# A change to a kernel

A Trainium2 kernel in raw Bass. Each change is traced through the code before it is run; then its result is given, and at the end why.

## The inputs

From the reference program:

~~~python
D_MODEL = 1024
BATCH = 1
SEQ = 1024
DEPTH = 1
EPS = 1e-6
A_WIDTH = 768
A_GROUPS = 4
A_GROUP_DIM = A_WIDTH // A_GROUPS
CHUNK = 128
B_PATTERNS = ((128, 1), (512, 4), (2048, 16))
B_GROUPS = len(B_PATTERNS)
B_HEADS_PER_GROUP = 4
B_HEADS = B_GROUPS * B_HEADS_PER_GROUP
B_HEAD_DIM = 64
B_QKV_WIDTH = B_HEADS * B_HEAD_DIM
B_OUT_WIDTH = B_HEADS_PER_GROUP * B_HEAD_DIM
BLOCK = 128
MEM_LEN = 256
M_HEADS = 4
M_HEAD_DIM = 128
M_WIDTH = M_HEADS * M_HEAD_DIM
N_BRANCHES = 3
REL_BUCKETS = 32
REL_MAX_DISTANCE = 2048
IN_SIZES = (A_WIDTH, A_WIDTH, A_WIDTH,
            B_QKV_WIDTH, B_QKV_WIDTH, B_QKV_WIDTH, B_OUT_WIDTH,
            M_WIDTH, M_WIDTH,
            N_BRANCHES * D_MODEL)
IN_TOTAL = sum(IN_SIZES)
_first_inputs = first_inputs
_narrow_inputs = first_inputs
SSM_GROUP = 16
SSM_GROUPS = D_MODEL // 64
SSM_WIDTH = SSM_GROUPS * SSM_GROUP
SSM_STATE = 64
DIFF_HEADS = D_MODEL // 256
DIFF_HEAD_DIM = 64
SWA_Q_HEADS = D_MODEL // 256
WINDOW = 128
def setup_inputs(seed=0):
    out = dict(first_inputs(seed))
    for name, value in second_inputs(seed + 1).items():
        if name != "x":
            out[name + "_2"] = value
    return out
def setup_inputs(seed=0):
    import zlib
    import numpy as np
    out = dict(_drawn_inputs(seed))
    spreads = {}
    factors = {'norm_gain_2': 4.228,
     'ssm_lam_re_2': 64.0,
     'ssm_lam_im_2': 13.908,
     'ssm_log_step_2': 4.008,
     'ssm_b_re_2': 3.707,
     'ssm_b_im_2': 34.595,
     'ssm_c_re_2': 3.7,
     'ssm_c_im_2': 30.508,
     'ssm_d_2': 3.159,
     'glu_w_2': 3.814,
     'glu_b_2': 8.0,
     'diff_subln_2': 8.0,
     'swa_sinks_2': 64.0}
    for name, (base, spread) in spreads.items():
        noise = np.random.default_rng([zlib.crc32(name.encode()), seed]).standard_normal(out[name].shape)
        drawn = base * np.exp(spread * noise) if base else spread * noise
        out[name] = __import__('jax').numpy.asarray(drawn.astype(out[name].dtype))
    for name, factor in factors.items():
        out[name] = (out[name] * factor).astype(out[name].dtype)
    return out
~~~

## The kernel

This version passes the check below. Parts that the changes do not touch are left out, as marked.

~~~python
import math
from contextlib import ExitStack
from dataclasses import dataclass
import numpy as np
import concourse.bass as bass
from concourse import mybir
ALU = mybir.AluOpType
ACT = mybir.ActivationFunctionType
AX_X = mybir.AxisListType.X
F32 = mybir.dt.float32
I32 = mybir.dt.int32
F32R = mybir.dt.float32r
P = 128
D = 1024
S = 1024
KT = D // P
TT = S // P
HALF = 512
EPS = 1e-6
HEAD_AT = (0, 2, 1, 3)
MEM = 256
A_WIDTH = 768
M_WIDTH = 512
SSM_GROUPS = 16
LAM_INIT = 0.8 - 0.6 * math.exp(0.0)
class Core:
    def __init__(self, nc, stack):
        self.nc, self.stack = nc, stack
        self.psum = stack.enter_context(nc.psum_tensor("psum", [P, 8, HALF], F32))
        self.names, self.sems = 0, []
    def sb(self, stack, name, shape, dt=F32):
        self.names += 1
        return stack.enter_context(self.nc.sbuf_tensor(f"{name}_{self.names}", shape, dt))
    def here(self):
        return -(-self.nc.sbuf_base // 32) * 32
    def over(self, name, shape, at, dt=F32):
        self.names += 1
        return self.nc.alloc_sbuf_tensor_at(f"{name}_{self.names}", shape, dt, offset=at)
    def sem(self, name):
        self.names += 1
        self.sems.append(self.nc.alloc_semaphore(f"{name}_{self.names}"))
        return self.sems[-1]
    def clear_semaphores(self, keep=()):
        self.nc.clear_and_free_semaphores([s for s in self.sems if s not in keep])
        self.nc.all_engine_barrier()
        self.sems = list(keep)
def bank(core, first, count=2):
    return core.psum[:, first:first + count, :].rearrange("p a b -> p (a b)")
HI, LO = 0, 1
PASSES = ((LO, HI), (HI, LO), (HI, HI))
def product(pe, out, lhs, rhs, tiles, depth=KT):
    for k in tiles:
        for n, (a, b) in enumerate(PASSES):
            last = pe.matmul(out, lhs(a, k), rhs(b, k), start=(k == 0 and n == 0),
                             stop=(k == depth - 1 and n == 2))
    return last
class Beside:
    def sync(self, sp, t):
        pass
# ... lines 60 to 65 stand in the diff
    def tensor_before(self, pe, s):
        pass
    def scalar_start(self, act):
        pass
    def vector_start(self, dve):
        pass
    def tensor(self, pe, t):
        pass
    def scalar(self, act, t):
        pass
    def vector(self, dve, t):
        pass
    def vector_end(self, dve):
        pass
    def tensor_end(self, pe):
        pass
    def tensor_mid(self, pe, s):
        pass
    def scalar_mid(self, act, s):
        pass
    def vector_mid(self, dve, s):
        pass
    def scalar_early(self, act, s):
        pass
    def vector_early(self, dve, s):
        pass
    def scalar_end(self, act):
        pass
    def gpsimd(self, pool):
        pass
class SplitTiles:
    def __init__(self, core, stack, tiles, double=(), shares=None):
        self.tiles, self.double = tiles, double
        self.n = sum(n for n, _ in tiles)
        self.raw = shares.raw if shares else core.sb(stack, "w_raw", [P, KT, P])
        self.parts = shares.parts if shares else core.sb(stack, "w_parts", [P, 2, 2, KT, P], F32R)
        self.loaded = core.sem("w_loaded")
        self.high = core.sem("w_high")
        self.low = core.sem("w_low")
        self.ahead, self.begun = False, 0
    def load_tile(self, sp, view):
        if isinstance(view, list):
            for m, part in enumerate(view):
                sp.dma_start(self.raw[:, :, 64 * m:64 * m + 64], part).then_inc(self.loaded, 16)
        else:
            sp.dma_start(self.raw[:, :, :], view).then_inc(self.loaded, 16)
    def split_high(self, act, i, u):
        extra = 0
        if isinstance(i, int):
            extra = sum(1 for j in range(2 * i + u + 1) if j in self.double)
        act.wait_ge(self.loaded, 16 * (2 * i + (u + 1 + extra)))
        act.copy(self.parts[:, u, HI, :, :], self.raw[:, :, :]).then_inc(self.high, 1)
# ... lines 118 to 132 left out
    def __init__(self, core, stack, weights, ncols, at=None, early=None):
# ... lines 134 to 140 left out
        self.loaded = [core.sem("w_loaded") for _ in range(2)]
# ... lines 142 to 191 left out
class Tile:
# ... lines 193 to 198 left out
    def extra(self, pe, run, s):
        pass
    def after(self, pe, run, s):
        pass
    def scalar(self, act, run, s):
        pass
    def scalar_end(self, act, run, s):
        pass
    def vector(self, dve, run, s):
        pass
class MapTile(Tile):
    def __init__(self, view, func, dst, wait=None, scale=1.0, order=lambda a: a, **more):
        super().__init__(view, **more)
        self.func, self.dst, self.wait, self.scale, self.order = func, dst, wait, scale, order
    def scalar(self, act, run, s):
        slot = run.slots[s]
        wait = self.wait and self.wait(slot.h)
# ... lines 216 to 229 left out
class HeadTile(Tile):
    def __init__(self, view, dst, col, same, scale, wait=None, order=lambda a: a, **more):
        super().__init__(view, **more)
        self.dst, self.col, self.same, self.scale, self.wait, self.order = dst, col, same, scale, wait, order
# ... lines 234 to 245 left out
    def scalar_end(self, act, run, s):
# ... lines 247 to 250 left out
            act.wait_ge(run.free[slot.bank], slot.prior + 1)
        act.activation(run.rs[:, q % 2, 0:self.width], bank(run.core, run.sum_banks[q % 2], 1)[:, 0:self.width],
                       ACT.Sqrt, bias=run.eps, scale=self.scale).then_inc(run.rooted, 1)
    def vector(self, dve, run, s):
        slot = run.slots[s]
        q = run.heads.index(s)
        rs = run.rs[:, q % 2, 0:self.width]
        if self.wait:
            dve.wait_ge(*self.wait)
        dve.wait_ge(run.rooted, q + 1)
        dve.reciprocal(rs, rs).then_inc(run.inverted, 1)
        dve.wait_ge(run.inverted, q + 1)
        dve.scalar_tensor_tensor(out=self.dst(slot.h), in0=self.order(run.out(s)), scalar=self.col,
                                 in1=self.order(rs), op0=ALU.mult, op1=ALU.mult).then_inc(run.free[slot.bank], 1)
@dataclass
class Slot:
    n: int
    h: int
    bank: int
    prior: int
    last: bool
class Dense:
    def __init__(self, core, w, src, tiles, beside=(), heads=None, eps=None, ahead=None, crossed=False):
        self.ahead = ahead
        self.core, self.w, self.src, self.tiles, self.beside, self.eps = core, w, src, tiles, beside, eps
        self.slots, uses = [], {}
        places = [(n, h) for n, tile in enumerate(tiles) for h in range(tile.halves)]
        if crossed:
            places[0:4] = [(0, 0), (1, 0), (0, 1), (1, 1)]
        for n, h in places:
            b = tiles[n].banks[n % 2][h]
            self.slots.append(Slot(n, h, b, uses.get(b, 0), h == tiles[n].halves - 1))
            uses[b] = uses.get(b, 0) + 1
        self.gates = [s for s, slot in enumerate(self.slots) if isinstance(tiles[slot.n], GateTile)]
        self.heads = [s for s, slot in enumerate(self.slots) if isinstance(tiles[slot.n], HeadTile)]
        self.made, self.mapped = core.sem("dense_made"), core.sem("dense_mapped")
        self.free = {b: core.sem(f"dense_free{b}") for b in uses}
        if heads:
            self.sq, self.rs, self.sum_banks = heads
            self.squared, self.summed, self.rooted, self.inverted = (
                core.sem("heads_" + n) for n in ("squared", "summed", "rooted", "inverted"))
    def first_slot(self, n):
        return next(s for s, slot in enumerate(self.slots) if slot.n == n)
    def out(self, s):
        slot = self.slots[s]
        return bank(self.core, slot.bank, 1)[:, 0:self.tiles[slot.n].width]
    def sync(self, sp):
        w, N = self.w, len(self.tiles)
        for work in self.beside:
            work.sync_start(sp)
        for n in range(min(3, N)):
            if n:
# ... lines 303 to 311 stand in the diff
            if slot.last and slot.n + 3 < N:
                sp.wait_ge(w.low, slot.n + 3)
                w.load_tile(sp, self.tiles[slot.n + 3].view)
        if self.ahead:
            sp.wait_ge(w.low, N)
            self.ahead.ahead_load(sp)
        for work in self.beside:
            work.sync_end(sp)
    def tensor(self, pe):
        for work in self.beside:
            work.tensor_start(pe)
        for s, slot in enumerate(self.slots):
            tile = self.tiles[slot.n]
            for work in self.beside:
                work.tensor_before(pe, s)
            src = self.src if tile.src is None else tile.src
            if slot.h == 0:
                pe.wait_ge(self.w.low, slot.n + 1)
                if tile.needs:
                    pe.wait_ge(*tile.needs)
            if slot.prior:
                pe.wait_ge(self.free[slot.bank], slot.prior)
            rhs = lambda part, k: src[:, part, k, tile.half(slot.h)]
            product(pe, self.out(s), self.w.lhs(slot.n % 2), rhs, range(1))
            if s:
                self.tiles[self.slots[s - 1].n].after(pe, self, s - 1)
            product(pe, self.out(s), self.w.lhs(slot.n % 2), rhs, range(1, KT // 2))
            for work in self.beside:
                work.tensor_mid(pe, s)
            last = product(pe, self.out(s), self.w.lhs(slot.n % 2), rhs, range(KT // 2, KT))
            (tile.extra(pe, self, s) or last).then_inc(self.made, 1)
            for work in self.beside:
                work.tensor(pe, s)
        tile.after(pe, self, s)
        for work in self.beside:
            work.tensor_end(pe)
    def scalar(self, act):
        w = self.w
        for work in self.beside:
            work.scalar_start(act)
        for n in range(w.begun, min(2, len(self.tiles))):
            w.split_high(act, n // 2, n % 2)
        for s, slot in enumerate(self.slots):
            tile = self.tiles[slot.n]
            for work in self.beside:
                work.scalar_mid(act, s)
            for work in self.beside:
                work.scalar_early(act, s)
            act.wait_ge(self.made, s + 1)
            tile.scalar(act, self, s)
            if slot.last and slot.n + 2 < len(self.tiles):
                w.split_high(act, slot.n // 2 + 1, slot.n % 2)
            for work in self.beside:
# ... lines 365 to 368 left out
        for work in self.beside:
            work.scalar_end(act)
    def vector(self, dve):
        w = self.w
        for work in self.beside:
            work.vector_start(dve)
        for n in range(w.begun, min(2, len(self.tiles))):
            w.split_low(dve, n // 2, n % 2)
        for s, slot in enumerate(self.slots):
            for work in self.beside:
                work.vector_mid(dve, s)
            for work in self.beside:
# ... lines 381 to 384 left out
            for work in self.beside:
# ... lines 386 to 388 left out
        for work in self.beside:
            work.vector_end(dve)
    def gpsimd(self, pool):
        for work in self.beside:
            work.gpsimd(pool)
def run_dense(core, run):
    with core.nc.Block(no_gpsimd_drain=True) as block:
# ... lines 396 to 400 left out
class FirstNorm(Beside):
    MIXED = (3, 7)
    def __init__(self, core, w, const_dram, cols_dram, const, cols, src, x, whole, unused, stat, gain, dst):
        self.core, self.w, self.const_dram, self.cols_dram, self.const, self.cols = (
            core, w, const_dram, cols_dram, const, cols)
# ... lines 406 to 421 left out
    def sync_start(self, sp):
        sp.dma_start(self.x[:, 0, :], self.src[0]).then_inc(self.x_loaded[0], 16)
        sp.dma_start(self.const[:, :], self.const_dram).then_inc(self.const_loaded, 16)
        sp.dma_start(self.cols[:, :], self.cols_dram).then_inc(self.const_loaded, 16)
        sp.dma_start(self.x[:, 1, :], self.src[1]).then_inc(self.x_loaded[1], 16)
    def sync(self, sp, s):
        if s == -1:
            for t in range(2, TT):
                sp.dma_start(self.x[:, t, :], self.src[t]).then_inc(self.x_loaded[t], 16)
    def root(self, act, t):
# ... lines 432 to 439 left out
        act.activation(self.std[:, t:t + 1], self.ssq[:, t:t + 1], ACT.Sqrt, bias=self.eps,
# ... lines 441 to 444 left out
    def scalar_start(self, act):
        act.wait_ge(self.primed, 1)
        act.activation(self.std[:, 0:1], self.ssq[:, 0:1], ACT.Sqrt).then_inc(self.primed, 1)
        act.wait_ge(self.primed, 2)
        self.root(act, 0)
        self.root(act, 1)
        self.root(act, 2)
        self.split(act, 0)
        self.w.split_high(act, 0, 0)
        self.root(act, 3)
        self.split(act, 1)
        self.root(act, 4)
        self.split(act, 2)
        self.split(act, 3)
        self.root(act, 5)
        self.w.split_high(act, 0, 1)
        self.root(act, 6)
        self.split(act, 4)
        self.root(act, 7)
        for t in range(5, TT):
            self.split(act, t)
# ... lines 466 to 491 left out
    def vector_start(self, dve):
        dve.memset(self.ssq[:, 0:1], 1.0).then_inc(self.primed, 1)
        for t in range(TT):
            self.scale(dve, t)
            if t == 1:
                dve.wait_ge(self.const_loaded, 32)
            if t >= 1:
                self.move(dve, t - 1)
            if t == 2:
                self.w.split_low(dve, 0, 0)
            if t == 4:
                self.split_low(dve, 3)
            if t == 6:
                self.w.split_low(dve, 0, 1)
        self.move(dve, TT - 1)
        self.split_low(dve, TT - 1)
        for name, factor in (("bqk", 64 ** -0.5), ("mq", 128 ** -0.5)):
            a, b = COL[name][0], COL[name][0] + (6 if name == "bqk" else 4)
            dve.tensor_scalar(self.cols[:, a:b], self.cols[:, a:b], factor, None, ALU.mult).then_inc(self.factored, 1)
# ... lines 511 to 535 left out
        self.core, self.rel, self.onehot_dram, self.scratch, self.back = core, rel, onehot_dram, scratch, back
# ... lines 537 to 539 left out
        self.rows = room[0:4, 6:8, :].rearrange("p a b -> p (a b)")[:, 0:1152].rearrange("p (g x) -> p g x", g=3)
        self.loaded, self.made, self.copied, self.saved, self.spread, self.tabled = (
            core.sem("bias_" + n) for n in ("loaded", "made", "copied", "saved", "spread", "tabled"))
    def sync(self, sp, s):
        if s == 2:
            sp.dma_start(self.hot, self.onehot_dram).then_inc(self.loaded, 16)
            sp.dma_start(self.rb, self.rel).then_inc(self.loaded, 16)
        if s == 8:
            sp.wait_ge(self.copied, 3)
            sp.dma_start(self.scratch.rearrange("g h x -> h g x"), self.rows).then_inc(self.saved, 16)
        if s == 10:
            sp.wait_ge(self.saved, 16)
            for g in range(3):
                width = 256 if g < 2 else P
                src = bass.AP(self.scratch.tensor, g * 4 * 384, [[1, P], [384, 4], [1, width]])
                sp.dma_start(self.back[:, 4 * g:4 * g + 4, 0:width], src).then_inc(self.spread, 16)
# ... lines 556 to 575 left out
        self.core, self.vT, self.v, self.ident, self.needs = core, vT, v, ident, needs
# ... lines 577 to 580 left out
        self.run, self.tiles = run, tiles
# ... lines 582 to 616 left out
class Attention(Beside):
    def __init__(self, core, stack, units, ident, p, pT, s_banks, t_bank, o_banks, first=0, needs=(),
                 lag=1):
        self.lag, self.ring = lag, len(p)
        self.core, self.units, self.ident, self.p, self.pT = core, units, ident, p, pT
# ... lines 622 to 645 left out
        d, before = self.units[u], len(self.s_banks)
# ... lines 647 to 667 left out
        d, before = self.units[u], len(self.o_banks)
# ... lines 669 to 695 left out
    def maxima(self, dve, u):
# ... lines 697 to 702 left out
        if d["bias"] is None:
            self.step(dve, dve.tensor_reduce(m, self.S_(u)[:, :, 0:d["width"]], AX_X, ALU.max))
        else:
            for h in range(4):
                last = dve.tensor_tensor_reduce(
                    self.p[u % ring][:, h, 0:d["width"]], self.S_(u)[:, h, 0:d["width"]], d["bias"][h],
# ... lines 709 to 756 left out
    def exps(self, act, u):
# ... lines 758 to 765 left out
        for h in range(4):
            into = self.p[u % self.ring][:, h, 0:d["width"]]
            src = self.S_(u)[:, h, 0:d["width"]] if d["bias"] is None else into
            last = act.activation(into, src, ACT.Exp, bias=self.negative[:, s, h:h + 1], accum_out=sums[:, h:h + 1])
        last.then_inc(self.exped, 1)
def stage_attention(core, units, ident, room, ahead=None):
    with ExitStack() as stack:
        p, pT = room
        work = Attention(core, stack, units, ident, p, pT, (0, 2), 4, (6, 7), lag=2)
        with core.nc.Block(no_gpsimd_drain=True) as block:
# ... lines 776 to 807 left out
def window_units(qkT, v, oT, table, table16, maxima, sums):
    units = []
    for g in range(3):
        for t in range(TT):
            before = (g == 0 and t > 0) or (g == 1 and t % 2 == 1)
            width = 256 if before else 128
            q, k, bias = [], [], []
            for h in HEAD_AT:
# ... lines 816 to 818 left out
                bias.append(table16[:, h, :] if g == 2 else table[:, 4 * g + h, 256 - width:256])
# ... lines 820 to 830 left out
            elif g == 1:
# ... lines 832 to 836 left out
            units.append(dict(width=width, q=q, k=k, bias=bias, sink=None, values=values, out=out,
                              store=(dst, view), keep=(maxima[:, at:at + 4], sums[:, at:at + 4])))
    return units
class Join(Beside):
    PLACES = 12 * P + 12
    def __init__(self, core, places_dram, sel_dram, maxima, sums, oT, ybT, ident, room):
        self.core, self.places_dram, self.sel_dram, self.ident = core, places_dram, sel_dram, ident
# ... lines 844 to 862 left out
    def sync(self, sp, s):
        if s == -1:
            sp.dma_start(self.places, self.places_dram).then_inc(self.loaded, 16)
            sp.dma_start(self.sel.rearrange("p t a f -> p (t a f)"), self.sel_dram).then_inc(self.loaded, 16)
# ... lines 867 to 903 left out
    def weights(self, dve):
# ... lines 905 to 923 left out
        wide = top.unsqueeze(1).to_broadcast([32, 3, P])
# ... lines 925 to 928 left out
        dve.tensor_tensor(m, m, wide, ALU.subtract).then_inc(self.topped, 1)
# ... lines 930 to 935 left out
        dve.tensor_tensor(m, m, wide, ALU.mult).then_inc(self.ready, 1)
# ... lines 937 to 940 left out
class MemNorm(Beside):
    def __init__(self, core, first, src, gain, memT, ident, eps, room, stat):
        self.core, self.first, self.src, self.gain, self.ident, self.eps = core, first, src, gain, ident, eps
# ... lines 944 to 951 left out
    def sync(self, sp, s):
        t = self.at(s, 0)
        if t is not None:
            if t:
                sp.wait_ge(self.turned, t)
            sp.dma_start(self.x, self.src[t]).then_inc(self.loaded, 16)
    def scalar(self, act, s):
        t = self.at(s, 1)
        if t is not None:
# ... lines 961 to 965 left out
            act.activation(self.root[:, t:t + 1], self.ssq[:, t:t + 1], ACT.Sqrt, bias=self.eps,
# ... lines 967 to 1000 left out
        self.core, self.mvT, self.mv, self.ident, self.free = core, mvT, mv, ident, free
# ... lines 1002 to 1021 left out
        self.core, self.ring, self.dst, self.ident, self.at, self.shared = core, ring, dst, ident, at, None
# ... lines 1023 to 1057 left out
class MergeTile(Tile):
    def __init__(self, view, b, j, col, work):
        super().__init__(view)
        self.b, self.j, self.col, self.work = b, j, col, work
    def extra(self, pe, run, s):
        return self.work.project(pe, run, s, self)
    def scalar(self, act, run, s):
        slot, work = run.slots[s], self.work
        if s >= 2:
            act.wait_ge(work.merged, s - 1)
        act.activation(work.gate[:, slot.h, :], run.out(s), ACT.Sigmoid,
                       bias=self.col).then_inc(run.free[slot.bank], 1)
    def vector(self, dve, run, s):
        slot, work = run.slots[s], self.work
        gate = work.gate[:, slot.h, :]
        into = work.mergedT[:, self.j, self.half(slot.h)]
        dve.wait_ge(run.free[slot.bank], slot.prior + 1)
        if work.order[0] == self.b:
            dve.tensor_tensor(into, bank(run.core, 2 + slot.h, 1), gate, ALU.mult).then_inc(work.merged, 1)
        else:
            work.steps += 1
            dve.tensor_tensor(gate, bank(run.core, 2 + slot.h, 1), gate, ALU.mult).then_inc(work.gated, 1)
            dve.wait_ge(work.gated, work.steps)
            dve.tensor_tensor(into, into, gate, ALU.add).then_inc(work.merged, 1)
class Projections(Beside):
    def __init__(self, core, order, depth, views, ys, low, high, raw, parts, gate, mergedT, split_at, needs):
        self.core, self.order, self.depth, self.views, self.ys, self.low, self.high = (
            core, order, depth, views, ys, low, high)
        self.raw, self.parts, self.gate, self.mergedT, self.split_at, self.needs = (
            raw, parts, gate, mergedT, split_at, needs)
        self.rows = [(b, k) for b in order for k in range(depth[b])]
        self.tiles = [(b, j) for b in order for j in range(KT)]
        self.steps = 0
        self.wp_loaded, self.wp_high, self.wp_low, self.y_high, self.y_low, self.merged, self.gated = (
            core.sem("merge_" + n) for n in ("wp_loaded", "wp_high", "wp_low", "y_high", "y_low", "merged", "gated"))
    def load(self, sp, n):
        b, j = self.tiles[n]
        if n:
            sp.wait_ge(self.wp_low, n)
        sp.dma_start(self.raw[b], self.views[b](j)).then_inc(self.wp_loaded, 16)
    def wp_split_high(self, act, n):
        b, j = self.tiles[n]
        act.wait_ge(self.wp_loaded, 16 * n + 16)
        act.copy(self.parts[b][:, HI, :, :], self.raw[b]).then_inc(self.wp_high, 1)
    def wp_split_low(self, dve, n):
        b, j = self.tiles[n]
        dve.wait_ge(self.wp_high, n + 1)
        dve.tensor_tensor(self.parts[b][:, LO, :, :], self.raw[b], self.parts[b][:, HI, :, :].bitcast(F32),
                          ALU.subtract).then_inc(self.wp_low, 1)
    def y_split_high(self, act, r):
        b, k = self.rows[r]
        act.copy(self.high[b][k], self.ys[b][:, k, :]).then_inc(self.y_high, 1)
    def y_split_low(self, dve, r):
        b, k = self.rows[r]
# ... lines 1112 to 1139 stand in the diff
    def vector(self, dve, s):
        if s % 2 and s // 2 + 1 < len(self.tiles):
            self.wp_split_low(dve, s // 2 + 1)
    def project(self, pe, run, s, tile):
        b, h = tile.b, s % 2
        if h == 0:
            pe.wait_ge(self.wp_low, s // 2 + 1)
        if s >= 2:
            pe.wait_ge(self.merged, s - 1)
        out = bank(self.core, 2 + h, 1)
        cols = slice(h * HALF, (h + 1) * HALF)
        first = self.rows.index((b, 0))
        rhs = lambda part, k: (self.low[b][:, k, cols], self.high[b][k][:, cols])[part == HI]
        for k in range(self.depth[b]):
            if tile.j == 0 and h == 0:
                pe.wait_ge(self.y_low, first + k + 1)
            last = product(pe, out, lambda part, k: self.parts[b][:, part, k, :], rhs, [k], depth=self.depth[b])
        return last
class SpatialValues(Beside):
    def __init__(self, core, vv, rows, spatial_dram, bias_dram, room, wide, stat, yaT, eps):
        self.core, self.vv, self.rows, self.spatial_dram, self.bias_dram = core, vv, rows, spatial_dram, bias_dram
        self.wide, self.yaT, self.eps = wide, yaT, eps
        self.held = room[:, 0:768].rearrange("p (c t) -> p c t", c=6)
        self.wT = room[:, 768:1280].rearrange("p (g t) -> p g t", g=4)
        self.bias = room[:, 1280:2048].rearrange("p (c t) -> p c t", c=6)
        self.part, self.ssq, self.root = stat[:, 0:2], stat[:, 2:4], stat[:, 4:6]
        self.steps = 0
        self.loaded, self.masked, self.mapped, self.squared, self.rooted, self.done, self.chain, self.made, \
            self.added = (core.sem("spatial_" + n) for n in (
                "loaded", "masked", "mapped", "squared", "rooted", "done", "chain", "made", "added"))
        self.finished = core.sem("spatial_finished")
    def mixed(self):
        return bank(self.core, 4)[:, 0:768].rearrange("p (c t) -> p c t", c=6)
    def step(self, dve, ins):
# ... lines 1174 to 1184 stand in the diff
                           pattern=[[0, 4], [1, P]], channel_multiplier=-1).then_inc(self.masked, 1)
    def scalar_early(self, act, s):
        if 1 <= s <= TT:
            t = s - 1
            act.wait_ge(self.squared, t + 1)
            act.activation(self.root[:, t % 2:t % 2 + 1], self.ssq[:, t % 2:t % 2 + 1], ACT.Sqrt,
                           bias=self.eps, scale=1 / A_WIDTH).then_inc(self.rooted, 1)
        if s < TT:
            if s >= 2:
                act.wait_ge(self.done, s - 1)
            act.activation(self.vv[:, s, :], self.vv[:, s, :], ACT.Gelu,
                           accum_out=self.part[:, s % 2:s % 2 + 1]).then_inc(self.mapped, 1)
    def vector_early(self, dve, s):
        if 1 <= s <= TT:
            t = s - 1
            x, root = self.vv[:, t, :], self.root[:, t % 2:t % 2 + 1]
            if t == 0:
                dve.wait_ge(self.loaded, 48)
            dve.wait_ge(self.rooted, t + 1)
            self.step(dve, dve.reciprocal(root, root))
            self.step(dve, dve.scalar_tensor_tensor(out=x, in0=x, scalar=root, in1=self.wide[:, 0, :],
                                                    op0=ALU.mult, op1=ALU.mult))
            dve.tensor_tensor(x, x, self.wide[:, 1, :], ALU.add).then_inc(self.done, 1)
        if s < TT:
            x, mean = self.vv[:, s, :], self.part[:, s % 2:s % 2 + 1]
            dve.wait_ge(self.mapped, s + 1)
            self.step(dve, dve.tensor_scalar(mean, mean, 1 / A_WIDTH, None, ALU.mult))
            self.step(dve, dve.tensor_scalar(x, x, mean, None, ALU.subtract))
            dve.tensor_tensor_reduce(bank(self.core, 6)[:, 0:A_WIDTH], x, x, 1.0, 0.0, ALU.mult, ALU.add,
                                     self.ssq[:, s % 2:s % 2 + 1]).then_inc(self.squared, 1)
        if 3 <= s < TT + 3:
            t = s - 3
            y = self.yaT[:, :, t * P:(t + 1) * P]
            dve.wait_ge(self.made, t + 1)
            if t:
                dve.wait_ge(self.finished, t)
            dve.tensor_tensor(self.held, self.mixed(), self.bias, ALU.add).then_inc(self.added, 1)
            dve.wait_ge(self.added, t + 1)
            dve.tensor_tensor(y, y, self.held, ALU.mult).then_inc(self.finished, 1)
    def tensor(self, pe, s):
        if 2 <= s < TT + 2:
            t = s - 2
            pe.wait_ge(self.done, t + 1)
            if t == 0:
                pe.wait_ge(self.masked, 1)
            else:
                pe.wait_ge(self.added, t)
            for c in range(6):
                for rows in ([slice(0, 64), slice(64, 128)] if c in (1, 4) else [slice(0, 128)]):
                    first = c * P + rows.start
                    last = pe.matmul(self.mixed()[rows, c, :], self.vv[:, t, first:first + rows.stop - rows.start],
                                     self.wT[:, first // 192, :], start=True, stop=True)
            last.then_inc(self.made, 1)
def stage_output(core, yT, weights, base_tile, gate_dram, dst, final):
    nc = core.nc
    with ExitStack() as stack:
# ... lines 1241 to 1266 left out
        with nc.Block(no_gpsimd_drain=True) as block:
# ... lines 1268 to 1300 left out
            def _(act):
# ... lines 1302 to 1305 left out
                def root(t):
# ... lines 1307 to 1312 left out
                    act.activation(stat[:, 1, t:t + 1], stat[:, 0, t:t + 1], ACT.Sqrt, bias=eps[:, 0:1],
# ... lines 1314 to 1364 left out
        self.core, self.cond_cols, self.ada, self.ada_b, self.gate_b = core, cond_cols, ada, ada_b, gate_b
# ... lines 1366 to 1370 left out
        self.loaded = [core.sem("ada_loaded") for _ in range(2)]
# ... lines 1372 to 1376 left out
    def sync(self, sp, s):
        if s == -1:
            sp.dma_start(self.cond, self.cond_cols).then_inc(self.cond_loaded, 16)
            sp.dma_start(self.gate, self.gate_b).then_inc(self.cond_loaded, 16)
        for m in self.parts(s):
            k, q = divmod(m, 4)
            if m >= 2:
                sp.wait_ge(self.weighed, m - 1)
            sp.dma_start(self.w[:, m % 2, :], self.ada[:, k, q * self.PART:(q + 1) * self.PART])\
              .then_inc(self.loaded[m % 2], 16)
        if s == self.SUM_AT + 2:
            sp.wait_ge(self.final, 2)
            sp.dma_start(self.gate_dram, self.gate).then_inc(self.saved, 16)
# ... lines 1390 to 1433 left out
class SsmMatrices(Beside):
    SAVE_AT = 30
    def __init__(self, core, stack, prm_dram, bc_dram, const, kept, phase, d_cols, room, room_free):
        N = SSM_GROUPS
# ... lines 1438 to 1451 left out
        self.loaded, self.chain, self.finished, self.saved = (
            core.sem("ssm_" + n) for n in ("loaded", "chain", "finished", "saved"))
    def sync(self, sp, t):
        if t == -1:
            for into, there in self.inputs:
                sp.dma_start(into[:], there).then_inc(self.loaded, 16)
        if t == self.SAVE_AT:
            sp.wait_ge(self.finished, 1)
            for there, made in self.kept:
                sp.dma_start(there, made[:, :, :]).then_inc(self.saved, 16)
    def sync_end(self, sp):
        sp.wait_ge(self.saved, 16 * len(self.kept))
    def gpsimd(self, pool):
        G, M_out, c_stack, prm, bc, tiny, whole, pre, pim, mats, tmp, phase, d_cols = self.memory
        chain, loaded, finished, sign, N = self.chain, self.loaded, self.finished, self.sign, SSM_GROUPS
# ... lines 1467 to 1561 left out
        wide = lambda v: v.unsqueeze(2).to_broadcast([P, N, N])
# ... lines 1563 to 1565 left out
        tt(B, b1, wide(fr), ALU.mult)
        tt(tmp[:, :, :], b2, wide(fi), ALU.mult)
        tt(B, B, tmp[:, :, :], ALU.add)
        tt(iB, b2, wide(fr), ALU.mult)
        tt(tmp[:, :, :], b1, wide(fi), ALU.mult)
# ... lines 1571 to 1574 left out
        def mix(out, r, i, x, y):
            tt(out, x, wide(r), ALU.mult)
            tt(tmp[:, :, :], y, wide(i), ALU.mult)
# ... lines 1578 to 1584 left out
class SsmTurns:
# ... lines 1586 to 1588 left out
    def gpsimd(self, pool):
# ... lines 1590 to 1603 left out
        while n < P:
            wide = lambda v: v.unsqueeze(2).to_broadcast([P, N, n])
            lower, upper, part = slice(0, n), slice(n, 2 * n), tmp[:, :, 0:n]
            tt(cos[:, :, upper], cos[:, :, lower], wide(pc), ALU.mult)
            tt(part, sin[:, :, lower], wide(ps), ALU.mult)
            tt(cos[:, :, upper], cos[:, :, upper], part, ALU.subtract)
            tt(sin[:, :, upper], sin[:, :, lower], wide(pc), ALU.mult)
            tt(part, cos[:, :, lower], wide(ps), ALU.mult)
# ... lines 1612 to 1649 left out
def stage_output_norm(core, room, stack, weights, base_tile, save_tile, gain, shift, const, eps, later, Gt, ahead):
# ... lines 1651 to 1670 left out
    with nc.Block(no_gpsimd_drain=True) as block:
# ... lines 1672 to 1725 left out
        def _(act):
# ... lines 1727 to 1730 left out
            def root(t):
# ... lines 1732 to 1735 left out
                act.activation(std[:, t:t + 1], ssq[:, t:t + 1], ACT.Sqrt, bias=eps[:, 0:1],
# ... lines 1737 to 1760 left out
        def _(dve):
# ... lines 1762 to 1770 left out
            def move(t):
# ... lines 1772 to 1776 left out
                wide = lambda v: v.unsqueeze(2).to_broadcast([P, KT, P])
                dve.tensor_tensor(part, turn_banks(t).rearrange("p (k s) -> p k s", k=KT), wide(gain),
                                  ALU.mult).then_inc(moved, 1)
                dve.wait_ge(moved, t + 1)
                dve.tensor_tensor(part, part, wide(shift), ALU.add).then_inc(shifted, 1)
# ... lines 1782 to 1815 left out
class Ssm(Beside):
    def __init__(self, core, u_tiles, u, U, W, tmp, Gt, T, M, M_swap, cos, sin, decay, glu, ys, sig, scratch_u, scratch_y,
                 M_dram, glu_dram, glu_b, yT, col7, shifts):
        self.core, self.u_tiles, self.u, self.U, self.W, self.tmp, self.Gt, self.T = core, u_tiles, u, U, W, tmp, Gt, T
# ... lines 1820 to 1841 left out
    def sync(self, sp, s):
        N, i = SSM_GROUPS, s - self.first
        if s == -1:
            sp.dma_start(self.glu, self.glu_dram).then_inc(self.weights, 16)
            sp.dma_start(self.M[:, :, :], self.M_dram).then_inc(self.swapped, 16)
            for h in range(2):
                sp.dma_start(self.M_swap[64 * h:64 * h + 64, :, :],
                             self.M_dram[64 - 64 * h:128 - 64 * h]).then_inc(self.swapped, 16)
        if i == -3:
            for j, tile in enumerate(self.u_tiles):
                self.evicted(sp, tile)
                sp.dma_start(self.scratch_u[8 * j:8 * j + 8].rearrange("g h t c -> (g h) (t c)"),
                             self.u[:, j, :]).then_inc(self.saved, 16)
        if i == -2:
            sp.wait_ge(self.saved, 32)
            for t in range(8):
                sp.dma_start(self.U[N * t:N * t + N, :, :],
                             self.scratch_u[:, :, t, :].rearrange("g h c -> h g c")).then_inc(self.spread, 16)
        if i == 7:
            sp.wait_ge(self.y_kept, 4)
            for t in range(8):
                sp.dma_start(self.scratch_y[:, :, t, :].rearrange("g h c -> h g c"),
                             self.M[N * t:N * t + N, :, :]).then_inc(self.y_saved, 16)
        if i == 8:
            sp.wait_ge(self.y_saved, 128)
            for j in range(2):
                sp.dma_start(self.ys[:, j, :], self.scratch_y[8 * j:8 * j + 8].rearrange("g h t c -> (g h) (t c)"))\
                  .then_inc(self.loaded, 16)
# ... lines 1870 to 1884 left out
    def steps_within(self, pe):
        N = SSM_GROUPS
# ... lines 1887 to 1919 left out
    def scalar_early(self, act, s):
# ... lines 1921 to 1934 left out
        if i == 11:
            for m in range(2):
                act.wait_ge(self.glu_made, m + 1)
                act.activation(self.sig[:, m, :], bank(self.core, 4 * m), ACT.Sigmoid,
                               bias=self.glu_b[:, m:m + 1]).then_inc(self.opened, 1)
# ... lines 1940 to 1973 left out
        self.loaded, self.made = core.sem("swa_far_loaded"), core.sem("swa_table_made")
    def sync(self, sp, s):
        if s == self.at:
            sp.wait_ge(*self.needs)
            sp.dma_start(self.far, self.far_dram).then_inc(self.loaded, 16)
# ... lines 1979 to 1984 left out
class DiffAttention(Beside):
    def __init__(self, core, stack, qT, kT, v, far, far_dram, lam, ident, p, pT, o, yT, subln, eps, sq):
        self.core, self.qT, self.kT, self.v, self.far, self.far_dram = core, qT, kT, v, far, far_dram
# ... lines 1988 to 1995 left out
        self.rows = core.sb(stack, "lam_rows", [P, 4 * 64])
# ... lines 1997 to 2010 left out
        self.after = after
# ... lines 2012 to 2024 left out
    def sync(self, sp, s):
        if s == -1:
            sp.dma_start(self.rows[:, :], self.lam).then_inc(self.lam_loaded, 16)
        if s == self.far_at:
            sp.dma_start(self.far, self.far_dram).then_inc(self.far_loaded, 16)
# ... lines 2030 to 2109 left out
        rows = self.rows.rearrange("p (i d) -> p i d", i=4)
# ... lines 2111 to 2150 left out
        rows = self.o[:, :, h * P:(h + 1) * P]
# ... lines 2152 to 2155 left out
        rows = self.o[:, :, h * P:(h + 1) * P]
# ... lines 2157 to 2222 left out
    def late_act(self, act, u):
        self.exps(act, u)
        if u - 1 in self.NORM_AT:
            h = self.NORM_AT.index(u - 1)
            act.wait_ge(self.squared, h + 1)
            act.activation(self.roots[h], self.roots[h], ACT.Sqrt, bias=self.eps, scale=1 / P).then_inc(self.rooted, 1)
# ... lines 2229 to 2237 left out
    def exps(self, act, u):
# ... lines 2239 to 2246 left out
        for m in range(2):
            last = act.activation(self.p[:, s, m, 0:width], self.p[:, s, m, 0:width], ACT.Exp,
                                  bias=self.negative[:, s, m:m + 1], accum_out=self.total[:, s, m:m + 1])
# ... lines 2250 to 2299 left out
                              order=by_group(rates[j // 2]), banks=four) for j in range(6)]
            bqk = COL["bqk"][0]
            queries = [HeadTile(at(2304, j), in_residues(qkT[:, j, :], rates[j // 2]), cols[:, bqk:bqk + 1], same64,
                                1 / 64, order=by_group(rates[j // 2]), banks=four) for j in range(6)]
            keys = [HeadTile(at(2304, 6 + j), in_residues(qkT[:, 6 + j, :], rates[j // 2]), cols[:, bqk + 6:bqk + 7],
                             same64, 1 / 64, order=by_group(rates[j // 2]), banks=four) for j in range(6)]
            tiles += values + queries + keys
            w_first = SplitTiles(core, stack, [(len(tiles), lambda j: tiles[0].view)], shares=w)
            w_first.begun = 2
            norm = FirstNorm(core, w_first, A["const"], A["cols"], const, cols, x_rows, qkT[:, 4:12, :],
                             qkT[:, 0:4, :], x1[:, 3, :], first_stat, col("norm_w"), hT)
            scratch = nc.dram_tensor("bias_scratch", (3, 4, 384), F32, kind="Internal").ap()
            back = x1[:, 0:3, :].rearrange("p a (b c) -> p (a b) c", b=4)
            biases = BiasRows(core, A["rel"], A["onehot"], scratch, back, mergedT, table, table16[:, :, :])
            turns = TurnValues(core, vT, v, ident, (biases.copied, 3))
            for tile in keys:
                tile.wait = (turns.turned, len(turns.pairs))
            run = Dense(core, w_first, hT, tiles, [norm, biases, turns],
                        heads=(x1[:, 3, :].rearrange("p (a b) -> p a b", a=2),
                               x1[:, 4, :].rearrange("p (a b) -> p a b", a=2), (4, 5)),
                        eps=eps[:, 0:1], crossed=True)
            turns.follow(run, values)
            run_dense(core, run)
            stage_attention(core, window_units(qkT, v, oT, table, table16, maxima, sums), ident,
                            room=([core.over("p", [P, 4, 256], parts_at + 4096 * i)[:, :, :] for i in range(3)],
                                  [core.over("pT", [P, 1024], parts_at + 12288)[:, :],
                                   core.sb(qkv_stack, "pT", [P, 1024])[:, :]]), ahead=w_middle)
        core.clear_semaphores(keep=[w_middle.loaded, w_middle.high, w_middle.low])
        gate_tile = lambda b, j: w_in[:, :, j * P + 5888 + D * b:(j + 1) * P + 5888 + D * b]
        order = (1, 2, 0)
        w_gates = SplitTiles(core, stack, [(24, lambda n: gate_tile(order[0], 0))], shares=w)
        middle.prepare(w_middle, maxima, sums, oT, ybT, stat, w_gates)
        run_dense(core, middle.run)
        core.clear_semaphores(keep=[w_gates.loaded, w_gates.high, w_gates.low])
        merge_run(core, A, w_gates, gate_tile, order, hT, mergedT, x1, x1_at, middle, cols, stack, eps)
        stack.close()
def merge_run(core, A, w, gate_tile, order, hT, mergedT, x1, x1_at, middle, cols, stack, eps):
    base, KB = middle.y_at, 1024
    gate_at = base + 40 * KB
    middle.stack.close()
    nc = core.nc
    ymT, yaT, ybT = middle.ymT, middle.yaT, x1[:, 6:8, :]
    room = core.sb(stack, "merge_room", [P, 15 * 256 + 6 + 24 * 256])
    gate = core.over("gate", [P, 2, HALF], gate_at)
    depth = (6, 2, 4)
    raw_at, parts_at = (gate_at + 4 * KB, gate_at + 4 * KB, base + 38 * KB), (base + 32 * KB, gate_at + 5 * KB, base + 32 * KB)
    stat = core.over("spatial_stat", [P, 6], gate_at + 15 * KB)
    raw = [core.over("wp_raw", [P, n, P], at)[:, :, :] for n, at in zip(depth, raw_at)]
    parts = [core.over("wp_parts", [P, 2, n, P], at, F32R) for n, at in zip(depth, parts_at)]
    row = lambda at: core.over("y_high", [P, S], at, F32R)[:, :]
    high = {1: [row(gate_at + (7 + 4 * k) * KB) for k in range(2)],
            2: [row(base + (16 + 4 * k) * KB) for k in range(4)],
# ... lines 2352 to 2358 stand in the diff
                            mergedT[:, 4:6, 0:A_WIDTH], stat, yaT, eps[:, 0:1])
    views = [lambda j, v=A[n].rearrange("(k p) n -> p k n", p=P): v[:, :, j * P:(j + 1) * P]
             for n in ("proj_a", "proj_b", "proj_m")]
    needs = {(2, 0): (spatial.made, TT), (0, 0): (spatial.finished, TT)}
    work = Projections(core, order, depth, views, (yaT, ybT, ymT), low, high, raw, parts, gate, mergedT, split_at, needs)
    gate0 = COL["gate_b"][0]
    tiles = [MergeTile(gate_tile(b, j), b, j, cols[:, gate0 + KT * b + j:gate0 + KT * b + j + 1], work)
             for b in order for j in range(KT)]
    run = Dense(core, w, hT, tiles, [spatial, work])
    needs[0, 0] = (spatial.finished, TT)
    needs[0, 2] = (run.made, 32)
    run_dense(core, run)
class Middle:
    A_COLS = 2 * 768 + 3 * D + KT
    def __init__(self, core, A, const, cols, x1, mergedT, hT, later, stack):
        self.core, self.A, self.const, self.cols, self.later = core, A, const, cols, later
        self.x1, self.mergedT, self.hT, self.outer = x1, mergedT, hT, stack
        self.ident, self.ones, self.eps = const[:, 0:128], const[:, 256:384], const[:, 384:385]
        self.col = lambda n: cols[:, COL[n][0]:COL[n][1]]
        w_in = A["w_in"].rearrange("(k p) n -> p k n", p=P)
        w_kv = A["m_w_kv"].rearrange("(k p) n -> p k n", p=P)
        half = lambda a, h: a[:, h * HALF:(h + 1) * HALF]
        self.yaT = x1[:, 0:6, :]
        self.mk = mergedT[:, 0, :].rearrange("p (h t) -> p h t", h=4)
        self.mv = mergedT[:, 1, :].rearrange("p (t d) -> p t d", t=2)
        self.mq = mergedT[:, 2:6, :]
        self.mvT = mergedT[:, 7, :].rearrange("p (j t) -> p j t", j=4)
        four = ((0, 1), (2, 3))
        at = lambda first, j: w_in[:, :, first + j * P:first + (j + 1) * P]
        self.tiles = [MapTile(at(5376, j), ACT.Silu, lambda h, j=j: half(self.ymT[:, j, :], h)) for j in range(4)]
        self.tiles += [MapTile(at(0, j), ACT.Gelu, lambda h, j=j: half(self.yaT[:, j, :], h),
                               wait=lambda h: (self.join.done, Join.DONE)) for j in range(6)]
        self.tiles += [GateTile(at(2 * A_WIDTH, j), ACT.Silu, lambda h, j=j: half(self.yaT[:, j, :], h))
                       for j in range(6)]
        mqs = [HeadTile(at(4864, j), lambda h, j=j: half(self.mq[:, j, :], h), self.col("mq")[:, j:j + 1], self.ones,
                        1 / 128, banks=four) for j in range(4)]
        mks = [HeadTile(w_kv[:, :, j * P:(j + 1) * P], lambda h, j=j: self.mk[:, j, :], self.col("mk")[:, j:j + 1],
                        self.ones, 1 / 128, banks=four, tokens=MEM) for j in range(4)]
        mvs = [MapTile(w_kv[:, :, M_WIDTH + j * P:M_WIDTH + (j + 1) * P], ACT.Copy, lambda h, j=j: self.mvT[:, j, :],
                       banks=four, tokens=MEM) for j in range(4)]
        self.last_mv = mvs[3]
        self.small = mks + mvs
        self.tiles += [mvs[0], mqs[0], mvs[1], mks[0], mqs[1], mvs[2], mks[1], mqs[2], mvs[3], mks[2], mqs[3], mks[3]]
        self.first_av = len(self.tiles)
        self.tiles += [MapTile(at(A_WIDTH, j), ACT.Copy, lambda h: self.ring[:, h, :],
                               wait=lambda h, j=j: self.turn_av.wait(2 * j + h)) for j in range(6)]
    def prepare(self, w, maxima, sums, oT, ybT, stat, ahead):
        core, A, later, mergedT, N = self.core, self.A, self.later, self.mergedT, SSM_GROUPS
        self.y_at = core.here()
        self.ymT = core.sb(self.outer, "ymT", [P, 4, S])
        self.stack = self.outer.enter_context(ExitStack())
# ... lines 2410 to 2434 left out
        units = [dict(width=MEM, q=[self.mq[:, h, t * P:(t + 1) * P] for h in range(4)],
                      k=[self.mk[:, h, :] for h in range(4)], bias=None, sink=None, keep=None,
# ... lines 2437 to 2453 left out
def second_block(core, A, const, cols, x1, x1_at, later, mergedT, out):
# ... lines 2455 to 2458 left out
    N, KB = SSM_GROUPS, 1024
    with ExitStack() as stack:
# ... lines 2461 to 2468 left out
        with ExitStack() as run_stack:
# ... lines 2470 to 2528 left out
            for t in range(TT):
                width = 256 if t else P
                rows = [slice(64 * (n // 2), 64 * (n // 2) + 64) for n in range(4)]
                units.append(dict(
# ... lines 2533 to 2535 left out
                    bias=[table[:, n, 256 - width:256] for n in range(4)],
# ... lines 2537 to 2574 left out
        core.clear_semaphores(keep=w_out.semaphores())
# ... lines 2576 to 2579 left out
        core = Core(nc, stack)
# ... lines 2581 to 2601 left out
    rows = np.zeros((33, 3, 384), np.float32)
    rows[32] = -1e30
# ... lines 2604 to 2646 left out
    I = {k: np.asarray(v) for k, v in inputs.items()}
# ... lines 2648 to 2694 left out
~~~

## The check

Each version is built for the chip and then run in the instruction-level simulator with its race detector on. The run must end, and the outputs must be finite and agree with the reference within bounds. A version can fail by a data race, a semaphore race, a deadlock, NaN or inf, wrong values, a read of memory that it has not written, or a refusal by the build. The simulator fills memory that was never written with NaN and refuses most reads of bytes that still belong to an earlier tile.

## Change 1, to the kernel above

~~~diff
--- before.py
+++ after.py
@@ -60,6 +60,8 @@
     def sync_end(self, sp):
         pass
     def sync_start(self, sp):
+        pass
+    def sync_second(self, sp):
         pass
     def tensor_start(self, pe):
         pass
@@ -303,9 +305,11 @@
                 sp.wait_ge(w.low, n)
             if n or not w.ahead:
                 w.load_tile(sp, self.tiles[n].view)
-            if n == 0:
-                for work in self.beside:
+            for work in self.beside:
+                if n == 0:
                     work.sync(sp, -1)
+                elif n == 1:
+                    work.sync_second(sp)
         for s, slot in enumerate(self.slots):
             for work in self.beside:
                 work.sync(sp, s)
@@ -1112,28 +1116,32 @@
         dve.wait_ge(self.y_high, r + 1)
         dve.tensor_tensor(self.low[b][:, k, :], self.ys[b][:, k, :], self.high[b][k].bitcast(F32),
                           ALU.subtract).then_inc(self.y_low, 1)
+    def sync_start(self, sp):
+        self.load(sp, 0)
     def sync(self, sp, s):
-        if s == -1:
-            self.load(sp, 0)
-        elif s == 0:
+        if s == 0:
             self.load(sp, 1)
-        elif s % 2 and s // 2 + 2 < len(self.tiles):
+        elif s > 0 and s % 2 and s // 2 + 2 < len(self.tiles):
             self.load(sp, s // 2 + 2)
     def splits(self, s):
         return [r for r, row in enumerate(self.rows) if self.split_at[row] == s]
+    def scalar_start(self, act):
+        for r in self.splits(-1):
+            self.y_split_high(act, r)
+        self.wp_split_high(act, 0)
+    def vector_start(self, dve):
+        for r in self.splits(-1):
+            self.y_split_low(dve, r)
+        self.wp_split_low(dve, 0)
     def scalar_early(self, act, s):
         for r in self.splits(s):
             b, k = self.rows[r]
             if (b, k) in self.needs:
                 act.wait_ge(*self.needs[b, k])
             self.y_split_high(act, r)
-        if s == 0:
-            self.wp_split_high(act, 0)
     def vector_early(self, dve, s):
         for r in self.splits(s):
             self.y_split_low(dve, r)
-        if s == 0:
-            self.wp_split_low(dve, 0)
     def scalar(self, act, s):
         if s % 2 and s // 2 + 1 < len(self.tiles):
             self.wp_split_high(act, s // 2 + 1)
@@ -1174,11 +1182,10 @@
         self.steps += 1
         ins.then_inc(self.chain, 1)
         dve.wait_ge(self.chain, self.steps)
-    def sync(self, sp, s):
-        if s == -1:
-            sp.dma_start(self.wide, self.rows).then_inc(self.loaded, 16)
-            sp.dma_start(self.wT, self.spatial_dram).then_inc(self.loaded, 16)
-            sp.dma_start(self.bias, self.bias_dram).then_inc(self.loaded, 16)
+    def sync_second(self, sp):
+        sp.dma_start(self.wide, self.rows).then_inc(self.loaded, 16)
+        sp.dma_start(self.wT, self.spatial_dram).then_inc(self.loaded, 16)
+        sp.dma_start(self.bias, self.bias_dram).then_inc(self.loaded, 16)
     def gpsimd(self, pool):
         pool.wait_ge(self.loaded, 48)
         pool.affine_select(out=self.wT, in_=self.wT, compare_op=ALU.is_ge, fill=0.0, base=0,
@@ -2352,7 +2359,7 @@
             0: [row(gate_at + (7 + 4 * k) * KB) for k in range(2)] + [row(base + 4 * k * KB) for k in range(4)]}
     low = {1: core.over("yb_low", [P, 2, S], x1_at + 24 * KB, F32R), 2: core.over("ym_low", [P, 4, S], base, F32R),
            0: core.over("ya_low", [P, 6, S], x1_at, F32R)}
-    split_at = {(1, 0): 0, (1, 1): 0, (2, 0): 12, (2, 1): 13, (2, 2): 14, (2, 3): 15, (0, 0): 28, (0, 1): 29}
+    split_at = {(1, 0): -1, (1, 1): -1, (2, 0): 12, (2, 1): 13, (2, 2): 14, (2, 3): 15, (0, 0): 28, (0, 1): 29}
     split_at.update({(0, k): 32 for k in range(2, 6)})
     spatial = SpatialValues(core, middle.vv, A["ln_rows"], A["spatial_w"], A["spatial_b"],
                             mergedT[:, 6:8, :].rearrange("p a b -> p (a b)"),
~~~

### Trace

1. The diff, in its order.
- `Beside` gains `sync_second`, a no-op.
- `Dense.sync`: the `n == 0` call `work.sync(sp, -1)` stays, and `n == 1` now calls `work.sync_second(sp)`, after that trip's `load_tile`.
- `Projections`: load 0 moves from `sync(-1)` to `sync_start`. The y splits numbered -1 and the split of weight tile 0 move to `scalar_start` and `vector_start`. Buffers are `raw[1]`, `parts[1]`, `high[1]`, `low[1]`; semaphores are `wp_loaded`, `wp_high`, `wp_low`, `y_high`, `y_low`.
- `SpatialValues`: three DMAs into `wide`, `wT` and `bias` move from `sync(-1)` to `sync_second`, on `loaded`.
- `split_at` of (1, 0) and (1, 1) goes from 0 to -1.

2. Does the new hook disturb other runs? The first context line of the hunk belongs to `sync_start`, which keeps a `pass`, and `sync_second` takes the existing `pass`. The loop still sends -1 to every `beside` at n=0, whether or not the tile itself was loaded ahead. At n=1 only `SpatialValues` overrides the hook, so the others do nothing. Runs of one tile would skip the hook, but the merge run has 24 tiles: `for b in order for j in range(KT)`, 3 × 8. The hook runs exactly once.

3. `Projections.sync` by hand. At s=-1: `if s == 0` fails, and Python gives -1 % 2 = 1, so without the guard the branch would be live; `s > 0` closes it. At s=0, `load(1)` waits `wp_low >= 1`. At s=1, 1//2+2 = 2, load 2. At s=13, load 8. At s=43, 21+2 = 23, the last. At s=45, 24 < 24 is false. Loads 0 to 23 each occur once. `wp_loaded` receives 16 per load and `wp_split_high(n)` waits `16 * n + 16`. Load n waits `wp_low >= n`, and that low split follows the high split of n-1 which waited for the full count. Thus only one of these DMAs is in flight, so no partial increments mix.

4. Do the start hooks form a cycle with SP? SP first issues load 0 with no wait, because `if n:` is false. ACT then performs y high 0 and 1, waits `wp_loaded >= 16`, copies, and raises `wp_high` to 1. DVE waits `y_high >= 1`, subtracts, waits `y_high >= 2`, subtracts, waits `wp_high >= 1`, and raises `wp_low` to 1. None of these needs PE or the main weights. Both engines next reach `w.split_high` and `w.split_low` for `range(w.begun, 2)`, in the same order.

5. Does the delayed spatial DMA deadlock? SP at n=1 waits `w.low >= 1`. Tile 0 was loaded ahead under the kept semaphores, and its low split needs only ACT's high split; neither waits for `spatial.loaded`. SP loads tile 1 and then issues the three DMAs, before the n=2 wait `w.low >= 2`. On Pool, `pool.wait_ge(self.loaded, 48)` simply sits longer. On DVE the first wait on 48 is in `vector_early` at s=1. Before it DVE does the low splits and s=0 work, whose requirement is ACT's Gelu (`mapped`) and slot 0's product. PE's slot 0 needs `w.low` 1, `wp_low` 1 and `y_low` 2, none from the spatial DMAs. PE first needs `masked` at s=2. All three transfers are already issued by then, so no cycle is found.

6. Counts of `loaded`: three DMAs of 16 give 48, and both waiters ask for 48. The Trainium skill's DMA page states that only the full increment proves all data landed. The total of 48 cannot be met early, since nothing else increments it.

7. Which bytes do the earlier accesses touch? With `gate_at = base + 40 KB`: `raw[1]` is 2 × 128 × 4 = 1 KiB at gate_at+4 to +5 KB. `parts[1]` is 2 KiB at +5 to +7. `high[1]` is two 4 KiB rows at +7 to +15. The gate is +0 to +4, and `stat` starts at +15. They are disjoint. The room that covers them is 15 × 256 + 6 + 24 × 256 words after `ymT`, whose 16 KiB end at base+16 KB; it ends 24 bytes past gate_at+15 KB, exactly covering `stat`. Could earlier use of these bytes still be running? `clear_semaphores` ends with `all_engine_barrier()` before `merge_run`. Load 0 previously also ran unguarded at the start of SP's stream, so it depended on that same barrier.

8. The y split is in place: `low[1]` lies at x1_at+24 KB, 8 KiB, and `ybT` is `x1[:, 6:8, :]`, the last 8 KiB of the 32 KiB `x1`. So DVE overwrites what ACT reads. `dve.wait_ge(self.y_high, r + 1)` orders row r's read before row r's overwrite, with rows separate. Rows in `order` (1, 2, 0) make `splits(-1)` equal [0, 1], and (2, 0) is r=2 at s=12, so the counts keep their order. `needs` names (2,0), (0,0) and (0,2), none in the -1 set; omitting that wait in `scalar_start` loses nothing. PE waits `y_low >= first + k + 1`, that is 1 and 2.

9. Can the later DMA collide in `mergedT`? `wide` covers rows 4 and 5, `room` rows 6 and 7. The merge writes row j at slots 2j and 2j+1, so row 4 first at s=8. DVE had to pass `loaded >= 48` at s=1 before that, which orders the DMA before every such write. `wT` is edited by Pool after 48 and read by PE after `masked`; `bias` is read by DVE after 48. No one reads these bytes before the DMA in this block. `vv` is defined in lines left out, but its accesses here keep their former waits.

10. Operands: the moved copy and subtract instructions are the same forms on ACT and DVE, in SBUF, with unchanged shapes and no added allocation. The reordered ACT work precedes the spatial Gelu at s=0 and shares no buffer with it.

11. The riskiest new access is the spatial DMA issued behind `w.low >= 1`; it closes because it is issued before the `w.low >= 2` wait, and its readers wait for 48. The early in-place y split closes through `y_high`. No printed line leaves a fault, so a pass is forecast, with the remaining doubt in unprinted lines.

Verdict before the run: it passes the check (chance of passing: 92 in 100).

### Result

The version passed the check. It also gave the right result on a Trainium2 chip.

## Why change 1 passed

A near version failed with a data race:

~~~text
RaceCondition: Single-core race (core 0)
READ(wp_raw_164_6546) without proper synchronization with prior op WRITE(wp_raw_164_6546) that updates merge_wp_loaded_194 to 48, but this READ only waited on merge_wp_loaded_194 >= 32 since its last clear or decrement (22 increments before that are not counted). The prior op is SDMA packets on HWDGE queue of SP (qSPDynamicHW) engines 0,1,2,3,4,5,6,7,8,9,10,11,12,13,14,15 (#122 on engine 0).
[cut]
~~~

From that version to this one:

~~~diff
--- before.py
+++ after.py
@@ -1122,5 +1122,5 @@
         if s == 0:
             self.load(sp, 1)
-        elif s % 2 and s // 2 + 2 < len(self.tiles):
+        elif s > 0 and s % 2 and s // 2 + 2 < len(self.tiles):
             self.load(sp, s // 2 + 2)
     def splits(self, s):
~~~

The place that could most easily break is `Projections.sync` at s = -1. `Dense.sync` still calls `work.sync(sp, -1)` at n = 0, and the old `if s == -1` branch that caught that call is gone. In Python -1 % 2 is 1 and -1 // 2 + 2 is 1, which is below 24. The line `elif s > 0 and s % 2 and s // 2 + 2 < len(self.tiles):` keeps the call from issuing anything.

The near version lacked `s > 0`, so it issued `load(1)` at s = -1 and again at s = 0. Both wait only for `wp_low >= 1`, so the second transfer can write `raw[1]` while it is split. Load 0 and the two loads of tile 1 bring `wp_loaded` to 48, but `wp_split_high(1)` waits for `16 * n + 16` = 32. That matches the message: a READ of `wp_raw` that waited for 32 against a WRITE that updates to 48. The message does not name the reader; likely it is that `act.copy`.

In this version each load runs once, and load n waits for `wp_low >= n`. So the last reader of tile n - 1 has finished and every wait names the full count. The deciding rule, that a read must be ordered after the write being read, here by a wait that covers its increment, comes from the message and agrees with the DMA page. A chip run of the near version: not run.

The trace in hindsight. Step 3 decided it: it ran s = -1, saw that the remainder is 1 and named `s > 0` as the line that closes it, which is what the near version's race shows. One detail of step 2 is false: the first context line of the hunk is `def sync_end(self, sp):`, and `sync_start` is only its third; the rest of that step holds. Steps 5 and 7 rest partly on left-out lines for the tile loaded ahead and for the room's place, and step 9 on them for `vv`. The simulator pass settles, for the simulator, the doubts about the later spatial DMAs and the early in-place split; the correct result on the chip is a separate observation.

To carry over. When a branch that caught a special index such as -1 is removed, evaluate the remaining conditions at that index with Python's floor division and remainder, then count the DMAs on the semaphore against the reader's wait.
